# A change to a kernel

A Trainium2 kernel in raw Bass. Each change is traced through the code before it is run; then its result is given, and at the end why.

## The inputs

From the reference program:

~~~python
D_MODEL = 1024
BATCH = 1
SEQ = 256
DEPTH = 1
CHUNK = 64
N_MEM = 256
EPS = 1e-6
SB_HEADS = 8
SB_HEAD_DIM = 64
SB_WIDTH = SB_HEADS * SB_HEAD_DIM
SB_Q_BLOCK = 128
GDN_HEADS = 4
GDN_HEAD_DIM = 128
GDN_WIDTH = GDN_HEADS * GDN_HEAD_DIM
CONV_WIDTH = 4
X_HEADS = 4
X_HEAD_DIM = D_MODEL // X_HEADS
PEER_HEADS = 8
PEER_KEYS = 128
PEER_EXPERTS = PEER_KEYS * PEER_KEYS
PEER_TOPK = 16
PEER_QDIM = 256
PEER_TOKEN_BLOCK = 128
IN_SPLIT_SIZES = (SB_WIDTH, SB_WIDTH, SB_WIDTH, GDN_WIDTH, GDN_WIDTH, GDN_WIDTH, GDN_WIDTH,
                  GDN_HEADS, GDN_HEADS, D_MODEL, D_MODEL)
IN_COLS = 3 * SB_WIDTH + 4 * GDN_WIDTH + 2 * GDN_HEADS + 2 * D_MODEL
DEPTH_2 = 2
D_FF = 2816
NSA_HEADS = 8
NSA_KV_GROUPS = 2
HEAD_DIM = 64
NSA_WIDTH = NSA_HEADS * HEAD_DIM
KV_WIDTH = NSA_KV_GROUPS * HEAD_DIM
CMP_BLOCK = 32
CMP_STRIDE = 16
CMP_HIDDEN = 128
SLC_BLOCK = 64
RATIO = SLC_BLOCK // CMP_STRIDE
SLC_TOP_N = 16
WINDOW = 512
Q_BLOCK = 128
FORCE_BONUS = 1e4
CONV_K = 3
def setup_inputs(seed=0):
    out = dict(first_inputs(seed))
    for name, value in second_inputs(seed + 1).items():
        if name != "x":
            out[name + "_2"] = value
    return out
def setup_inputs(seed=0):
    import zlib
    import numpy as np
    out = dict(_drawn_inputs(seed))
    spreads = {}
    factors = {'g_cross': 3.41,
     'l0_cmp_pe_k_2': 8.0,
     'l1_ffn1_post_g_2': 2.889,
     'l1_w_dec1_2': 8.0,
     'l1_w_dec2_2': 8.0,
     'l1_k_k_2': 2.915,
     'l1_lnx_b_2': 5.228,
     'l1_ffn2_pre_g_2': 3.286,
     'l1_ffn2_post_g_2': 4.484}
    for name, (base, spread) in spreads.items():
        noise = np.random.default_rng([zlib.crc32(name.encode()), seed]).standard_normal(out[name].shape)
        drawn = base * np.exp(spread * noise) if base else spread * noise
        out[name] = __import__('jax').numpy.asarray(drawn.astype(out[name].dtype))
    for name, factor in factors.items():
        out[name] = (out[name] * factor).astype(out[name].dtype)
    return out
~~~

## The kernel

This version passes the check below. Parts that the changes do not touch are left out, as marked.

~~~python
from contextlib import ExitStack
import numpy as np
import concourse.bass as bass
from concourse import mybir
F32 = mybir.dt.float32
F32R = mybir.dt.float32r
U32 = mybir.dt.uint32
ACT = mybir.ActivationFunctionType
ALU = mybir.AluOpType
AX = mybir.AxisListType
P = 128
D = 1024
T = 256
KT = D // P
TB = T // P
# ... lines 16 to 45 left out
CONST_TILES = ["ones", "identity", "head_ones", "upto", "neg_suffix", "neg_ones", "strict", "level0"] + [f"inner{i}" for i in (1, 3, 5)]
# ... lines 47 to 72 left out
def const_tiles():
    s, t = np.arange(P)[:, None], np.arange(P)[None, :]
    tiles = {
        "ones": np.ones((P, P)), "identity": s == t, "head_ones": s // 64 == t // 64,
        "upto": s <= t, "neg_suffix": -1.0 * (s >= t), "neg_ones": -np.ones((P, P)),
# ... lines 78 to 86 left out
    for tb in range(TB):
# ... lines 88 to 99 left out
class Signals:
    def __init__(self, bank):
        self.bank, self.names = bank, {}
    def __getitem__(self, name):
        if name not in self.names:
            self.names[name] = self.bank[len(self.names)]
# ... lines 106 to 113 left out
        self.engine, self.semaphore, self.count = engine, semaphore, 0
    def did(self, instruction):
        instruction.then_inc(self.semaphore, 1)
        self.count += 1
    def settle(self):
        self.engine.wait_ge(self.semaphore, self.count)
class Weights:
    def __init__(self, nc, ctx, dram):
        sb = lambda name, slots, dtype: ctx.enter_context(nc.sbuf_tensor(name, [P, slots, CHUNK], dtype))
# ... lines 123 to 183 left out
class Kernel:
    def __init__(self, nc, ctx, dram):
        self.nc, self.ctx, self.dram = nc, ctx, dram
        self.banks = [[ctx.enter_context(nc.semaphore(f"stage{b}_{i}")) for i in range(56)]
# ... lines 188 to 194 left out
        self.ps = ctx.enter_context(nc.psum_tensor("ps", [P, 8, 512], F32))
        self.consts = self.sbuf(ctx, "consts", len(CONST_ROWS), P)
        self.columns = self.sbuf(ctx, "columns", N_COLUMNS)
        self.x = self.sbuf(ctx, "x_residual", KT, T)
        self.xn = self.sbuf(ctx, "x_normed", KT, T)
        self.late_scale = self.sbuf(ctx, "late_scale", T)
        self.token_scale = self.sbuf(ctx, "token_scale", TB)
    def sbuf(self, ctx, name, *shape, dtype=F32):
        self.tensors += 1
        return ctx.enter_context(self.nc.sbuf_tensor(f"{name}_{self.tensors}", [P, *shape], dtype))
    def pair(self, ctx, name, *shape):
        return Pair(self.sbuf(ctx, f"{name}_high", *shape, dtype=F32R), self.sbuf(ctx, f"{name}_low", *shape, dtype=F32R))
    def const(self, name):
        return self.consts[:, CONST_ROWS.index(name), :]
    def column(self, name, tile):
        at, _ = COLUMN_AT[name]
        return self.columns[:, at + tile:at + tile + 1]
    def eps(self, times=1):
        return self.const("misc")[:, EPS_AT[times]:EPS_AT[times] + 1]
# ... lines 214 to 217 left out
    def stage(self):
        signals = Signals(self.banks[self.stage_number % 2])
# ... lines 220 to 224 left out
        sp.sem_clear(s)
def over(ap, n):
    return ap.unsqueeze(1).broadcast_to([ap.shape[0], n, ap.shape[1]])
# ... lines 228 to 235 stand in the diff
                sp.dma_start(k.consts[:, 0:2, :], k.dram["consts"][:, 0:2, :]).then_inc(S["ones_loaded"], 16)
                sp.dma_start(k.consts[:, MISC, :], k.dram["consts"][:, MISC, :]).then_inc(S["misc_loaded"], 16)
                sp.dma_start(k.columns[:, :], k.dram["columns"]).then_inc(S["columns_loaded"], 16)
# ... lines 239 to 243 left out
            def _(act):
# ... lines 245 to 248 left out
                    act.activation(squares[:, 2 * q:2 * q + 2, :], k.x[:, 2 * q:2 * q + 2, :], ACT.Square)\
                       .then_inc(S["squares_ready"], 1)
                act.wait_ge(S["ones_loaded"], 16)
# ... lines 252 to 258 stand in the diff
            def _(pe):
# ... lines 260 to 268 stand in the diff
                for q in range(1, 4):
                    v.wait_ge(S["squares_ready"], q + 1)
                    own.settle()
                    own.did(v.tensor_tensor(squares[:, 0:2, :], squares[:, 0:2, :], squares[:, 2 * q:2 * q + 2, :], ALU.add))
# ... lines 273 to 284 stand in the diff
    def first(self, q):
        late = self.k.xn[:, 2 * q:2 * q + 2, :]
        self.own.did(self.v.tensor_tensor(late, late, over(self.k.late_scale[:, :], 2), ALU.mult))
    def second(self, q):
        pair = slice(2 * q, 2 * q + 2)
        self.own.settle()
        return self.v.tensor_tensor(self.k.x[:, pair, :], self.k.x[:, pair, :], self.k.xn[:, pair, :], ALU.add)
class FinalGain:
    def __init__(self, k, v, gain):
        self.k, self.v, self.gain = k, v, gain
    def tile(self, t):
        return self.v.tensor_scalar(self.k.xn[:, t, :], self.k.x[:, t, :], self.k.column(self.gain, t), None, ALU.mult)
# ... lines 297 to 301 left out
    tiles, count = k.w.arrived(pe, width), CHUNK // width
# ... lines 303 to 306 left out
        for tb in range(TB):
# ... lines 308 to 310 left out
def feature_tiles(k, pe, bank, moving, tiles):
    for t in range(KT):
        last = product(pe, k.ps[:, bank, 0:T], tiles[:, t, :], moving[:, t, :], start=t == 0, stop=t == KT - 1)
    last.then_inc(k.w.used, 1)
def project_residual(k, parts, gain, after, tokens=None, make=None):
    S, stale = k.stage()
    first = k.w.taken + (make.chunks if make else 0)
    base = 4 if make else 0
    with ExitStack() as ctx:
        squares, root = k.sbuf(ctx, "squares", KT, T), k.sbuf(ctx, "root", TB)
        table_load = k.sbuf(ctx, "table_load", 1)
        with k.nc.Block() as block:
# ... lines 323 to 329 left out
            def _(act):
                if make:
                    make.scalar(act, S)
                act.activation(table_load[:, :], k.const("ones")[:, 0:1], ACT.Sqrt)
                for i in range(KT):
# ... lines 335 to 338 left out
                    act.activation(after.high[:, i, :], k.x[:, i, :], ACT.Copy, scale=k.column(gain, i))\
                       .then_inc(S["high_ready"], 1)
                    if tokens is not None:
                        act.activation(tokens[:, i, :], k.x[:, i, :], ACT.Copy, scale=k.column(gain, i))
                act.wait_ge(S["sums_ready"], 1)
                act.activation(root[:, :], k.ps[:, 4 - base, 0:TB], ACT.Sqrt, bias=k.eps(), scale=1.0 / D)\
                   .then_inc(S["root_ready"], 1)
            @block.tensor
            def _(pe):
# ... lines 348 to 362 left out
                keep_warm(k, pe, 3, base + 1)
                pe.wait_ge(S["most_added"], 1)
                pe.wait_ge(S["squares_ready"], KT)
                for tb in range(TB):
                    for t in (0, KT - 1):
                        last = pe.matmul(k.ps[:, 4 - base, tb:tb + 1], squares[:, t, P * tb:P * tb + P], k.const("ones")[:, 0:1],
                                         start=t == 0, stop=t > 0)
                last.then_inc(S["sums_ready"], 1)
                keep_warm(k, pe, 1, base + 1)
            @block.vector
            def _(v):
# ... lines 374 to 376 left out
                def behind(i):
# ... lines 378 to 386 left out
                    v.scalar_tensor_tensor(after.low[:, i, :], k.x[:, i, :], k.column(gain, i),
# ... lines 388 to 397 left out
                v.reciprocal(k.token_scale[:, :], root[:, :])
class NsaHeads:
# ... lines 400 to 406 left out
    def __init__(self, k, ctx, m):
        sb = lambda name, *shape: k.sbuf(ctx, name, *shape)
        self.k, self.m = k, m
        self.first = k.w.taken
        self.squares, self.scale = sb("squares", KT, T), sb("inverse_rms", 2, T)
        self.by_token, self.table_load = sb("inverse_rms_tokens", TB), sb("table_load", 1)
# ... lines 413 to 423 left out
        h, tb = self.items[i]
# ... lines 425 to 440 left out
    def tensor(self, pe, S):
# ... lines 442 to 496 left out
        def transposes(i):
# ... lines 498 to 501 left out
            for b in range(2):
                for c in range(tb + 1):
                    last = pe.transpose(k.ps[:, 4 + i % 2, P * (2 * b + c):P * (2 * b + c) + P],
                                        self.p[:, i % self.RING, T * b + P * c:T * b + P * c + P], k.const("identity"))
# ... lines 506 to 545 left out
        keep_warm(k, pe, 12, 5)
        for i in range(self.N):
# ... lines 548 to 550 left out
            if i == self.BEHIND:
                keep_warm(k, pe, 4, 1)
                pe.wait_ge(S["cmp_probs_ready"], 1)
                for n in range(TB * NSA_GROUPS):
                    last = pe.transpose(k.ps[:, 2, P * n:P * n + P],
                                        self.c[:, NSA_REP * n:NSA_REP * n + NSA_REP, :].rearrange("p j n -> p (j n)"),
                                        k.const("identity"))
# ... lines 558 to 562 left out
    def scalar(self, act, S):
# ... lines 564 to 578 left out
        act.wait_ge(front["sum_ready"], 1)
# ... lines 580 to 629 left out
    def vector(self, v, S, own):
# ... lines 631 to 655 left out
        def inverses(i):
            v.wait_ge(S["totals"], i + 1)
            v.reciprocal(total[:, i, :], total[:, i, :]).then_inc(S["inverses"], 1)
# ... lines 659 to 686 left out
        def compressed_gated():
# ... lines 688 to 692 left out
            own.did(v.reciprocal(c_total[:, :], c_total[:, :]))
# ... lines 694 to 716 left out
        for t in range(KT):
            last = v.tensor_scalar(m["w_g"][:, t, :], m["w_g"][:, t, :], k.column(self.gain, t), None, ALU.mult)
# ... lines 719 to 722 left out
        own.did(v.reciprocal(self.scale[:, 1, :], self.scale[:, 0, :]))
        own.settle()
        by_column = self.scale[:, 1, :]
        for tb in range(TB):
            v.tensor_tensor_reduce(out=self.scale[:, 0, P * tb:P * tb + P], in0=self.scale[:, 1, P * tb:P * tb + P],
                                   in1=k.const("identity"), scale=1.0, scalar=0.0, op0=ALU.mult, op1=ALU.add,
# ... lines 729 to 790 left out
class RwkvNorm:
# ... lines 792 to 794 left out
    def __init__(self, k, ctx, m, parts):
        self.k, self.m, self.parts = k, m, parts
        sb = lambda name, *shape: k.sbuf(ctx, name, *shape)
        self.squares, self.spread = sb("head_squares", KT, T), sb("spread", RW_HEADS, RW_DIM)
# ... lines 799 to 803 left out
    def bank(self, q):
        return self.k.ps[:, q, :].rearrange("p (k n) -> p k n", k=2)
    def tensor(self, pe, S):
        k, y = self.k, self.k.xn
# ... lines 808 to 825 left out
    def scalar(self, act, S):
        k, m, y, norm = self.k, self.m, self.k.xn, self.norm
        for q in range(4):
            pair = slice(2 * q, 2 * q + 2)
            act.wait_ge(S["centred"], q + 1)
            act.activation(self.squares[:, pair, :], self.bank(q), ACT.Square).then_inc(S["head_squares"], 1)
        act.wait_ge(S["square_sums"], 1)
        act.activation(norm[0:RW_HEADS, 0, :], k.ps[0:RW_HEADS, 4, 0:T], ACT.Sqrt, bias=k.eps(640)[0:RW_HEADS, :],
                       scale=1.0 / RW_DIM).then_inc(S["head_roots"], 1)
        for t in range(KT):
            act.activation(m["bonus"][:, t, :], m["bonus"][:, t, :], ACT.Identity, bias=k.column("l1_lnx_b_2", t))\
# ... lines 837 to 841 left out
    def vector(self, v, S, own):
        k, m, y, norm = self.k, self.m, self.k.xn, self.norm
        v.scalar_tensor_tensor(self.centre[:, :], k.const("head_ones"), -1.0 / RW_DIM, k.const("identity"),
# ... lines 845 to 848 left out
        v.reciprocal(norm[0:RW_HEADS, 1, :], norm[0:RW_HEADS, 0, :]).then_inc(S["inverses"], 1)
        def scaled(q):
            v.wait_ge(S["spread_out"], q + 1)
            for t in (2 * q, 2 * q + 1):
                own.did(v.tensor_scalar(y[:, t, :], self.bank(q)[:, t % 2, :], k.column("l1_lnx_g_2", t), None, ALU.mult))
            own.settle()
            pair = slice(2 * q, 2 * q + 2)
            v.tensor_tensor(y[:, pair, :], y[:, pair, :], self.bank(4 + q), ALU.mult).then_inc(S["scaled"], 1)
# ... lines 857 to 877 left out
        low(2)
        gated(3)
        low(3)
def project_late(k, gain, parts, make, banks=(0, 1, 2, 3), sum_bank=4):
# ... lines 882 to 889 stand in the diff
                clear(sp, stale)
                make.load(sp, S)
                k.w.load_ahead(sp, first, KT - 1)
            @block.scalar
            def _(act):
                if make.roots_first:
                    act.activation(table_load[:, :], k.const("ones")[:, 0:1], ACT.Sqrt)
                make.scalar(act, S)
                if not make.roots_first:
                    act.activation(table_load[:, :], k.const("ones")[:, 0:1], ACT.Sqrt)
                k.w.round_high(act, first)
                for i in range(KT):
                    act.wait_ge(k.w.used, first + i + 1)
                    act.activation(squares[:, i, :], k.ps[:, banks[i % 4], 0:T], ACT.Square).then_inc(S["squares_ready"], 1)
# ... lines 904 to 910 stand in the diff
                make.tensor(pe, S)
                first_three = [k.w.arrived(pe) for _ in range(3)]
                for n, t in enumerate(make.order):
                    pe.wait_ge(S["parts_ready"], make.ready(n))
                    for i, tiles in enumerate(first_three):
                        last = product(pe, k.ps[:, banks[i], 0:T], tiles[:, t, :], parts[:, t, :],
                                       start=n == 0, stop=n == KT - 1)
                        if n == KT - 1:
                            last.then_inc(k.w.used, 1)
                for i in range(3, KT):
                    if i >= 4:
# ... lines 922 to 932 stand in the diff
                make.vector(v, S, own)
                k.w.split_low(v, first)
                for i in range(KT):
                    v.wait_ge(S["squares_ready"], i + 1)
                    v.tensor_scalar(k.xn[:, i, :], k.ps[:, banks[i % 4], 0:T], k.column(gain, i), None, ALU.mult)\
# ... lines 938 to 942 left out
                            own.did(ins)
                        else:
                            ins.then_inc(S["most_added"], 1)
# ... lines 946 to 952 stand in the diff
    CONV, QK, COPIED, Z, ALL = 12, 20, 24, 28, 44
    BA_BEFORE, BA_CHUNKS = 4, 4
    BA_LAST = BA_BEFORE + BA_CHUNKS - 1
# ... lines 956 to 963 left out
    with k.nc.Block() as block:
# ... lines 965 to 972 left out
        def _(pe):
            first_three = [k.w.arrived(pe) for _ in range(3)]
            for t in range(KT):
                pe.wait_ge(S["parts_ready"], t + 1)
                for bank, tiles in enumerate(first_three):
                    last = product(pe, k.ps[:, bank, 0:T], tiles[:, t, :], m["parts"][:, t, :], start=t == 0,
# ... lines 979 to 981 left out
            for i in range(3, ALL):
                if i == MEM_SUM:
                    pe.wait_ge(S["mem_added"], 3)
                    pe.matmul(k.ps[:, 7, 0:T], k.const("ones"), sq[:, 0, :], start=True, stop=True)\
                      .then_inc(S["mem_sum"], 1)
                if BA_BEFORE <= i <= BA_LAST:
                    pe.wait_ge(S["small_loaded"], 32)
                    tb, half = (i - BA_BEFORE) // 2, (i - BA_BEFORE) % 2
                    for t in range(4 * half, 4 * half + 4):
                        last = pe.matmul(k.ps[:, 6, 8 * tb:8 * tb + 8], k.xn[:, t, P * tb:P * tb + P],
# ... lines 992 to 1003 left out
                if i == SUMS_AFTER:
# ... lines 1005 to 1008 left out
                    for t in range(KT):
                        pe.matmul(norm_bank(t), k.const("ones"), sq[:, t, :], start=True, stop=True)\
                          .then_inc(S["sums"], 1)
        @block.vector
        def _(v):
# ... lines 1014 to 1025 left out
            def convolve(i):
                own.settle()
                for j in range(CONV_TAPS):
# ... lines 1029 to 1031 left out
                    x, g = m["conv_in"][:, tile, j:j + T], k.column("gdn_conv", CONV_TAPS * tile + j)
# ... lines 1033 to 1041 left out
            def normalise(i):
# ... lines 1043 to 1050 left out
                if 0 <= t < KT:
                    v.wait_ge(S["roots"], 1)
                    own.did(v.reciprocal(sq[:, t, :], sq[:, t, :]))
# ... lines 1054 to 1056 left out
            def mem_norm(i):
                if i == MEM_SCALE:
                    v.wait_ge(S["mem_root"], 1)
                    own.did(v.reciprocal(mem_scale[:, 1, :], mem_scale[:, 0, :]))
                t = i - MEM_TILES
                if 0 <= t < KT:
                    if t == 0:
                        own.settle()
                    v.scalar_tensor_tensor(mem[:, t, :], mem[:, t, :], k.column("g_mem", t), mem_scale[:, 1, :],
# ... lines 1066 to 1072 left out
            def normed(t):
                v.scalar_tensor_tensor(k.xn[:, t, :], k.x[:, t, :], k.column("g_mix", t), k.late_scale[:, :],
                                       ALU.mult, ALU.mult).then_inc(S["normed"], 1)
            normed(0)
            for t in range(KT):
# ... lines 1078 to 1080 left out
                v.tensor_tensor(m["parts"].low[:, t, :], k.xn[:, t, :], m["parts"].high[:, t, :].bitcast(F32),
# ... lines 1082 to 1103 left out
        def _(act):
            a = m["decay"]
            for t in range(KT):
                act.wait_ge(S["normed"], t + 1)
                act.activation(m["parts"].high[:, t, :], k.xn[:, t, :], ACT.Copy).then_inc(S["high_ready"], 1)
            k.w.round_high(act, first)
            for i in range(COPIED):
# ... lines 1111 to 1120 left out
                if i == MEM_SUM:
                    act.wait_ge(S["mem_sum"], 1)
                    act.activation(mem_scale[:, 0, :], k.ps[:, 7, 0:T], ACT.Sqrt, bias=k.eps(), scale=1.0 / D)\
# ... lines 1124 to 1129 left out
                if i == BA_LAST + 1:
# ... lines 1131 to 1135 left out
                    act.activation(a[:, 2], a[:, 2], ACT.Ln, bias=1.0).then_inc(S["softplus_log"], 1)
# ... lines 1137 to 1150 left out
            for i in range(Z, ALL):
# ... lines 1152 to 1155 left out
                if i == SUMS_AFTER + 1:
                    act.wait_ge(S["eps_added"], KT)
                    act.activation(sq[:, :, :], sq[:, :, :], ACT.Sqrt).then_inc(S["roots"], 1)
# ... lines 1159 to 1166 left out
def stick_breaking(k, m):
    S, stale = k.stage()
    H, SEG, SKEW = SB_HEADS, 3 * P, 3
    first = k.w.taken
    with ExitStack() as ctx:
        z = k.sbuf(ctx, "z_scaled", H, SEG)
        w = k.sbuf(ctx, "softplus", H, SEG)
        a = m["conv_in"][:, :, :].rearrange("p c n -> p (c n)")[:, 0:H * SEG].rearrange("p (h n) -> p h n", h=H)
        mask = k.sbuf(ctx, "segment_mask", SEG)
        table_load = k.sbuf(ctx, "table_load", 1)
        def half(h):
            return slice(64 * (h % 2), 64 * (h % 2) + 64)
        with k.nc.Block() as block:
# ... lines 1180 to 1184 left out
            def _(pe):
# ... lines 1186 to 1202 left out
                keep_warm(k, pe, 8, 6)
# ... lines 1204 to 1219 left out
            def _(act):
# ... lines 1221 to 1223 left out
                act.activation(table_load[:, :], k.const("ones")[:, 0:1], ACT.Exp)
# ... lines 1225 to 1228 left out
                for h in range(H):
                    act.wait_ge(S["exps"], h + 1)
                    act.activation(w[:, h, :], w[:, h, :], ACT.Ln, bias=1.0).then_inc(S["log_ready"], 1)
# ... lines 1232 to 1335 left out
    for bank in (1, 4):
        own.did(v.memset(k.ps[:, bank:bank + 2, 0:64 * size], 0.0))
    own.settle()
def level0(k, v, own, S, lt, u, g):
# ... lines 1340 to 1343 left out
    v.tensor_tensor(u[:, g, :, :], u[:, g, :, :], over(k.const("identity"), size), ALU.add).then_inc(S["level0"], 1)
def invert_vector(k, v, S, x, u, pc, groups, negative=False):
# ... lines 1346 to 1374 left out
def gdn_chunks(k, m):
    S, stale = k.stage()
    H = GDN_HEADS
    q, kk, vv = (lambda h: m["qkv"][:, h, :]), (lambda h: m["qkv"][:, 4 + h, :]), (lambda h: m["qkv"][:, 8 + h, :])
    with ExitStack() as ctx:
        sb = lambda name, *shape: k.sbuf(ctx, name, *shape)
# ... lines 1381 to 1385 left out
        tail, bias = sb("exp_to_end_columns", 2, H), sb("not_upto", P)
# ... lines 1387 to 1508 left out
                        v.tensor_scalar(wide_g[:, tb, h, :], k.const("ones"), m["decay"][:, 1, tb, h:h + 1],
                                        None, ALU.mult)
                        last = v.tensor_scalar(wide_b[:, tb, h, :], k.const("ones"),
                                               m["beta"][:, tb, h:h + 1], None, ALU.mult)
# ... lines 1513 to 1561 left out
class MergedBranches:
# ... lines 1563 to 1565 left out
        sb, H = (lambda name, *shape: k.sbuf(ctx, name, *shape)), GDN_HEADS
        self.part, self.squares = sb("gated", 2, 2, T), sb("head_squares", H, T)
        self.norm, self.spread, self.select = sb("norms", 2, T), sb("spread", H, P), sb("select", 2 * H - 1)
        self.table_load = sb("table_load", 1)
# ... lines 1570 to 1577 left out
        for i, tiles in enumerate(first_three):
# ... lines 1579 to 1608 left out
    def vector(self, v, S, own):
        k, m, o, H, merged, first = self.k, self.m, self.m["o_gdn"], GDN_HEADS, self.merged, self.first
        bank = lambda i: k.ps[:, i % 4, :].rearrange("p (b n) -> p b n", b=2)
        gates = m["gates"][:, :, :].rearrange("p (b i) n -> p b i n", b=2)
        own.did(v.memset(self.select[:, :], 0.0))
        own.did(v.tensor_copy(self.spread[0:H, :, :], k.const("identity")[0:H, 0:H].unsqueeze(2).broadcast_to([H, H, P])))
# ... lines 1615 to 1617 left out
        v.reciprocal(self.norm[0:H, 1, :], self.norm[0:H, 0, :]).then_inc(S["inverses"], 1)
# ... lines 1619 to 1647 left out
        for i in range(KT):
# ... lines 1649 to 1651 left out
            v.tensor_tensor(self.part[:, i % 2, :, :], gates[:, :, i, :], bank(i), ALU.mult).then_inc(S["tile_gated"], 1)
# ... lines 1653 to 1659 left out
    def scalar(self, act, S):
# ... lines 1661 to 1673 left out
        for i in range(KT):
            k.w.round_high(act, first + min(i + 2, KT))
            act.wait_ge(S["tile_merged"], i + 1)
            act.activation(self.merged.high[:, i, :], k.xn[:, i, :], ACT.Copy).then_inc(S["merged_high"], 1)
def token_mixer(k, mem, mem_parts, parts):
    with ExitStack() as ctx:
        sb = lambda name, *shape: k.sbuf(ctx, name, *shape)
# ... lines 1681 to 1699 left out
class CrossHeads:
# ... lines 1701 to 1706 left out
        self.table_load = k.sbuf(ctx, "table_load", 1)
# ... lines 1708 to 1801 left out
    def vector(self, v, S, own):
# ... lines 1803 to 1809 left out
        def probs(i):
            v.wait_ge(S["exps_ready"], i + 1)
            v.reciprocal(total[:, i:i + 1], total[:, i:i + 1]).then_inc(S["inverses"], 1)
# ... lines 1813 to 1869 left out
        sb = lambda name, *shape, dtype=F32: k.sbuf(ctx, name, *shape, dtype=dtype)
# ... lines 1871 to 1882 left out
def peer_experts(k, ctx, parts):
    S, stale = k.stage()
# ... lines 1885 to 1889 left out
    sb = lambda name, *shape, dtype=F32: k.sbuf(ctx, name, *shape, dtype=dtype)
# ... lines 1891 to 1901 left out
    with k.nc.Block() as block:
# ... lines 1903 to 1912 left out
        def _(pe):
# ... lines 1914 to 1921 left out
            for n in range(N):
# ... lines 1923 to 1929 left out
                if n == 2:
                    for i in range(4):
                        for t in range(4):
                            last = pe.transpose(k.ps[:, 4 + i, P * t:P * t + P],
                                                k.xn[:, 4 * (i % 2) + t, P * (i // 2):P * (i // 2) + P],
                                                k.const("identity"))
                        last.then_inc(S["transposed"], 1)
            key_scores(N - 1)
            def total_to_features(tb):
                for half in range(2):
                    pe.wait_ge(S["totals_out"], 2 * tb + half + 1)
                    for t in range(4):
                        at = P * (4 * half + t)
                        last = pe.transpose(k.ps[:, 4 + 2 * tb + half, P * t:P * t + P], totals[:, tb, at:at + P],
                                            k.const("identity"))
                    last.then_inc(S["features_ready"], 1)
            pe.wait_ge(S["scores_out"], N)
            for i in range(SLOTS_ALL):
# ... lines 1948 to 1951 left out
                pe.wait_ge(S["diagonals"], i + 1)
# ... lines 1953 to 1961 left out
            for tb in range(TB):
                for half in range(2):
                    pe.wait_ge(S["x_squares"], 2 * tb + half + 1)
                    for t in range(4 * half, 4 * half + 4):
                        pe.matmul(k.ps[:, X_SUM, P * tb:P * tb + P], k.const("ones"), x_squares[:, t, tb, :],
                                  start=t == 0, stop=t == KT - 1)
        @block.scalar
        def _(act):
# ... lines 1970 to 2005 left out
            for g, group in enumerate(groups):
# ... lines 2007 to 2022 left out
                for n in group:
# ... lines 2024 to 2026 left out
                    act.activation(diagonal[:, n % DIAGONALS, :], k.const("identity"), ACT.Copy, scale=weights[:, n:n + 1])\
                       .then_inc(S["diagonals"], 1)
# ... lines 2029 to 2053 left out
        def _(v):
# ... lines 2055 to 2093 left out
            def gates_of(j):
                v.wait_ge(S["gate_exps"], j + 1)
                own.did(v.reciprocal(route.total[:, j, :], route.total[:, j, :]))
# ... lines 2097 to 2136 left out
def late_parts_tensor(k, pe, S, parts, squares, sum_bank, warm=6):
    keep_warm(k, pe, warm, 3)
    first_three = [k.w.arrived(pe) for _ in range(3)]
    def sums(q):
        pe.wait_ge(S["squares_ready"], q + 1)
        for t in (2 * q, 2 * q + 1):
            last = pe.matmul(k.ps[:, sum_bank, 0:T], k.const("ones"), squares[:, t, :], start=t == 0, stop=t == KT - 1)
        return last
    for t in range(KT):
        if t in (2, 4, 6):
            sums(t // 2 - 1)
        if t == 6:
            sums(3).then_inc(S["sum_ready"], 1)
        pe.wait_ge(S["parts_ready"], t + 1)
        for bank, tiles in enumerate(first_three):
            last = product(pe, k.ps[:, bank, 0:T], tiles[:, t, :], parts[:, t, :], start=t == 0, stop=t == KT - 1)
            if t == KT - 1:
                last.then_inc(k.w.used, 1)
def late_parts_scalar(k, act, S, src, gain, parts, squares):
    for q in range(4):
        act.wait_ge(S["x_ready"], q + 1)
        for t in (2 * q, 2 * q + 1):
            act.activation(parts.high[:, t, :], src[:, t, :], ACT.Copy, scale=k.column(gain, t)).then_inc(S["high_ready"], 1)
        act.activation(squares[:, 2 * q:2 * q + 2, :], src[:, 2 * q:2 * q + 2, :], ACT.Square).then_inc(S["squares_ready"], 1)
def late_parts_vector(k, v, S, src, gain, parts, update):
    update.first(0)
    update.second(0).then_inc(S["x_ready"], 1)
    for q in range(4):
        if q < 3:
            update.first(q + 1)
        for t in (2 * q, 2 * q + 1):
            v.wait_ge(S["high_ready"], t + 1)
            v.scalar_tensor_tensor(parts.low[:, t, :], src[:, t, :], k.column(gain, t), parts.high[:, t, :].bitcast(F32),
# ... lines 2170 to 2172 left out
def ffn(k, name, final=None):
    S, stale = k.stage()
    first = k.w.taken
    pre, post = f"{name}_pre_g_2", f"{name}_post_g_2"
    def up_done(f):
        return first + 2 * (f + 1) + max(f - 1, 0)
    with ExitStack() as ctx:
        sb = lambda name, *shape: k.sbuf(ctx, name, *shape)
# ... lines 2181 to 2187 stand in the diff
        acc = k.ps[:, 4:8, :].rearrange("p b (two n) -> p (b two) n", two=2)
        with k.nc.Block() as block:
            @block.sync
            def _(sp):
                clear(sp, stale)
# ... lines 2193 to 2203 stand in the diff
                    moving = h_parts[:, f % 2, :]
                    for o in range(KT):
                        for n, (w, m) in enumerate(((tiles.high, moving.high), (tiles.high, moving.low),
                                                    (tiles.low, moving.high))):
                            last = pe.matmul(acc[:, o, :], w[:, o, :], m, start=f == n == 0 and o % 2 == 0,
                                             stop=f == FT - 1 and n == 2, skip_group_check=True)
# ... lines 2210 to 2213 left out
                for f in range(1, FT):
                    if f >= 2:
                        pe.wait_ge(S["hidden_ready"], f - 1)
                    for b in range(2):
                        if f > 1 or b:
                            feature_tiles(k, pe, 2 * (f % 2) + b, x_parts, k.w.arrived(pe))
# ... lines 2220 to 2229 stand in the diff
                if final:
                    act.activation(own_scale[:, 0, :], k.ps[:, X_SUM, 0:T], ACT.Sqrt, bias=k.eps(), scale=1.0 / D)\
                       .then_inc(S["own_root"], 1)
                k.w.round_high(act, first)
                if final:
                    act.wait_ge(S["mean_ready"], 1)
                    act.activation(scale[:, 0, :], scale[:, 1, :], ACT.Sqrt).then_inc(S["root_ready"], 1)
                else:
                    act.wait_ge(S["sum_ready"], 1)
                    act.activation(scale[:, 0, :], k.ps[:, 4, 0:T], ACT.Sqrt, bias=k.eps(), scale=1.0 / D)\
                       .then_inc(S["root_ready"], 1)
                act.activation(table_load[:, :], k.const("ones")[:, 0:1], ACT.Silu)
                k.w.round_high(act, first + 1)
                for f in range(FT):
                    act.wait_ge(S["gate_scaled"], f + 1)
                    act.activation(gate[:, f % 2, :], gate[:, f % 2, :], ACT.Silu).then_inc(S["gate_ready"], 1)
                    if f == FT - 1:
                        act.activation(table_load[:, :], k.const("ones")[:, 0:1], ACT.Sqrt)
                    k.w.round_high(act, up_done(f + 1) if f + 1 < FT else first + 3 * FT - 1)
                for b in range(4):
                    if b < 3:
                        act.wait_ge(S["pairs_done"], b + 1)
                    else:
                        act.wait_ge(k.w.used, first + 3 * FT)
                    act.activation(squares[:, 2 * b:2 * b + 2, :], acc[:, 2 * b:2 * b + 2, :], ACT.Square)\
                       .then_inc(S["squares_ready"], 1)
                if final:
                    act.wait_ge(S["x_scaled"], 4)
# ... lines 2258 to 2266 stand in the diff
                own = Steps(v, S["vector_steps"])
                late_parts_vector(k, v, S, src, pre, x_parts, FinalGain(k, v, final) if final else LateBranch(k, v, own))
                if final:
                    v.wait_ge(S["own_root"], 1)
                    own.did(v.tensor_scalar(scale[:, 0, :], k.ps[:, X_SUM, 0:T], EPS / D, EPS * EPS, ALU.mult, ALU.add))
                k.w.split_low(v, first)
                if final:
                    own.settle()
                    v.wait_ge(S["sum_ready"], 1)
                    v.scalar_tensor_tensor(scale[:, 1, :], k.ps[:, 4, 0:T], 1.0 / D, scale[:, 0, :], ALU.mult, ALU.add)\
                     .then_inc(S["mean_ready"], 1)
                v.wait_ge(S["root_ready"], 1)
                own.did(v.reciprocal(scale[:, 1, :], scale[:, 0, :]))
                own.settle()
                for f in range(FT):
# ... lines 2282 to 2304 left out
                    if final and f == 1:
                        v.wait_ge(S["own_root"], 1)
                        v.reciprocal(own_scale[:, 1, :], own_scale[:, 0, :]).then_inc(S["own_scale"], 1)
# ... lines 2308 to 2310 left out
                own.settle()
                v.wait_ge(S["squares_ready"], 7)
                own.did(v.tensor_tensor(squares[:, 0:2, :], squares[:, 0:2, :], squares[:, 4:6, :], ALU.add))
                own.settle()
# ... lines 2315 to 2324 stand in the diff
                    pool.wait_ge(S["own_scale"], 1)
                    for q in range(4):
                        pair = slice(2 * q, 2 * q + 2)
                        pool.tensor_tensor(k.x[:, pair, :], k.xn[:, pair, :], over(own_scale[:, 1, :], 2), ALU.mult)\
                            .then_inc(S["x_scaled"], 1)
def nsa_mixer(k):
    with ExitStack() as ctx:
        sb = lambda name, *shape: k.sbuf(ctx, name, *shape)
# ... lines 2333 to 2337 left out
        project_late(k, "l0_mix_post_g_2", m["parts"], NsaHeads(k, ctx, m), banks=(6, 7, 2, 3))
def short_conv(k, v, own, m, z, copied, step):
# ... lines 2340 to 2344 left out
    elif step <= CONV2_TAPS:
        tap = step - 1
        own.settle()
        for i in range(4):
            w, x, y = k.column("l0_conv_w_2", CONV2_TAPS * i + tap), z[:, i, tap:tap + T], o[:, 4 + i, :]
            if tap == 0:
                own.did(v.tensor_scalar(y, x, w, k.column("l0_conv_b_2", i), ALU.mult, ALU.add))
# ... lines 2352 to 2357 left out
def rwkv_mixer(k):
    with ExitStack() as ctx:
        sb = lambda name, *shape: k.sbuf(ctx, name, *shape)
        m = {"v_tok": sb("v_tok", TB, D), "g": sb("rwkv_g", KT, T), "bonus": sb("bonus", KT, T),
             "ar": sb("a_and_r", KT, TB, 2, P), "bk": sb("b_and_k", 2, KT, T), "carry": sb("carry", KT)}
        m |= {"a": m["bk"][:, 0, :, :], "k": m["bk"][:, 1, :, :], "r": m["ar"][:, :, :, 1, :]}
        with ExitStack() as early:
            eb = lambda name, *shape: k.sbuf(early, name, *shape)
# ... lines 2366 to 2371 left out
        with ExitStack() as late:
            parts = k.pair(late, "moving", KT, T)
            project_late(k, "l1_mix_post_g_2", parts, RwkvNorm(k, late, m, parts), banks=(0, 1, 4, 5), sum_bank=2)
def make_spread(k, v, spread):
    return v.tensor_copy(spread[0:RW_HEADS, :, :], k.const("identity")[0:RW_HEADS, 0:RW_HEADS].unsqueeze(2)
                         .broadcast_to([RW_HEADS, RW_HEADS, RW_DIM]))
def rwkv_project(k, m):
    S, stale = k.stage()
# ... lines 2380 to 2390 left out
    with ExitStack() as ctx:
        sb = lambda name, *shape: k.sbuf(ctx, name, *shape)
        h = sb("h_shifted", KT, T + 1)
        down = [sb("w_dec1", KT, LORA), sb("w_g1", KT, GATE_LORA), sb("w_a1", KT, LORA)]
        w_dec_a, w_g = sb("w_dec2_a2", D), sb("w_g2", D)
# ... lines 2396 to 2402 left out
        root, scale = hidden[:, 0, :], hidden[:, 1, :]
        norm, inverse_norm = hidden[0:H2, 0, :], hidden[0:H2, 1, :]
        squares = down[0][:, :, :].rearrange("p k n -> p (k n)").rearrange("p (i n) -> p i n", i=2)
        rk = w_dec_a[:, :].rearrange("p (i n) -> p i n", i=4)
        spread = w_g[:, :].rearrange("p (h n) -> p h n", n=RW_DIM)
        delta = run = inverse = k.xn
        spare = k.late_scale[:, 0:5 * KT].rearrange("p (c k) -> p c k", k=KT)
# ... lines 2410 to 2413 left out
        two = lambda bank: k.ps[:, bank, :].rearrange("p (k n) -> p k n", k=2)
        moving = lambda c: mix[c // KT % 2]
        with k.nc.Block() as block:
# ... lines 2417 to 2424 left out
            def _(pe):
# ... lines 2426 to 2471 left out
                def values_by_tokens(q):
                    pe.wait_ge(S["bonus_made"], q + 1)
                    for tb in range(TB):
                        for t in (2 * q, 2 * q + 1):
                            at = T * tb + P * (t % 2)
                            last = pe.transpose(k.ps[:, 4 + q, at:at + P], m["v"][:, t, P * tb:P * tb + P],
                                                k.const("identity"))
                    last.then_inc(S["values_turned"], 1)
                for t in range(KT):
                    pe.wait_ge(S["squares_ready"], t // 2 + 1)
                    last = pe.matmul(k.ps[:, 7, 0:T], k.const("ones"), branch_squares[:, t, :], start=t == 0, stop=t == KT - 1)
                last.then_inc(S["sum_ready"], 1)
                keep_warm(k, pe, 12, 6)
# ... lines 2485 to 2517 left out
                for i, src in enumerate((m["a"], m["k"])):
                    if i:
                        pe.wait_ge(S["k_done"], 1)
                    for half in range(2):
                        for t in range(4):
                            last = pe.transpose(k.ps[:, 2 * i + half, P * t:P * t + P], src[:, 4 * half + t, 0:P],
                                                k.const("identity"))
# ... lines 2525 to 2527 left out
            def _(act):
# ... lines 2529 to 2534 left out
                act.wait_ge(S["sum_ready"], 1)
                act.activation(root, k.ps[:, 7, 0:T], ACT.Sqrt, bias=k.eps(), scale=1.0 / D).then_inc(S["root_ready"], 1)
# ... lines 2537 to 2544 left out
                def head_root(half):
                    act.wait_ge(S["norms"], half + 1)
                    act.activation(norm, norm, ACT.Sqrt).then_inc(S["roots"], 1)
                def lora_out(n):
                    for t in range(KT):
                        act.wait_ge(S["lora_ready"], KT * n + t + 1)
                        src = k.ps[:, 4 + (KT * n + t) % 3, 0:T]
                        if n == 0:
                            ins = act.activation(m["sig"][:, t, :], src, ACT.Sigmoid, bias=k.column("l1_w0_2", t))
                        elif n == 2:
                            ins = act.activation(m["a"][:, t, :], src, ACT.Sigmoid, bias=k.column("l1_a0_2", t))
# ... lines 2556 to 2561 left out
                for c in range(END):
# ... lines 2563 to 2585 left out
                    if c in (11, 12):
# ... lines 2587 to 2590 left out
                        for t in range(4 * (c - 11), 4 * (c - 11) + 4):
                            act.activation(gate[:, t, :], m["a"][:, t, :], ACT.Identity, scale=k.column("l1_k_a_2", t),
                                           bias=ungated[:, t:t + 1]).then_inc(S["gate_ready"], 1)
# ... lines 2594 to 2613 left out
            def _(v):
# ... lines 2615 to 2647 left out
                            own.did(v.tensor_tensor_scan(run[:, t, b], k.const("ones"), m["sig"][:, t, b], 0.0,
                                                         ALU.mult, ALU.add))
# ... lines 2650 to 2680 left out
                def inverses(half):
                    v.wait_ge(S["roots"], half + 1)
                    if half:
                        v.wait_ge(S["spread_out"], 2)
                    v.reciprocal(inverse_norm, norm).then_inc(S["inverses"], 1)
# ... lines 2686 to 2731 left out
                v.wait_ge(S["sum_ready"], 1)
# ... lines 2733 to 2811 left out
        sb = lambda name, *shape: k.sbuf(ctx, name, *shape)
# ... lines 2813 to 2819 left out
        for tb in range(TB):
            rwkv_chunk(k, m, tb)
def rwkv_chunk(k, m, tb):
    S, stale = k.stage()
# ... lines 2824 to 2833 left out
    with k.nc.Block() as block:
# ... lines 2835 to 2838 left out
        def _(pe):
# ... lines 2840 to 2848 left out
            for j in range(KT):
                pair = k.ps[:, 6 + j // 4, P * (j % 4):P * (j % 4) + P]
                if tb:
                    pe.matmul(pair, m["ar"][:, j, tb, 0, :], m["state"][:, j, :], start=True, stop=False,
                              skip_group_check=True)
# ... lines 2854 to 2860 left out
            for j in range(KT):
                pair = k.ps[:, 6 + j // 4, P * (j % 4):P * (j % 4) + P]
                if tb:
                    pe.matmul(pair, m["state"][:, j, :], m["ar"][:, j, tb, 1, :], start=True, stop=False,
                              skip_group_check=True)
# ... lines 2866 to 2913 left out
        def _(pool):
            for g in range(GROUPS):
                pool.tensor_copy(u[:, g, :, :], over(k.const("identity"), 4)).then_inc(S["identities"], 1)
# ... lines 2917 to 2948 left out
    S, stale = k.stage()
# ... lines 2950 to 3001 left out
    for name, tiles in COLUMNS:
# ... lines 3003 to 3066 left out
~~~

## The check

Each version is built for the chip and then run in the instruction-level simulator with its race detector on. The run must end, and the outputs must be finite and agree with the reference within bounds. A version can fail by a data race, a semaphore race, a deadlock, NaN or inf, wrong values, a read of memory that it has not written, or a refusal by the build. The simulator fills memory that was never written with NaN and refuses most reads of bytes that still belong to an earlier tile.

## Change 1, to the kernel above

~~~diff
--- before.py
+++ after.py
@@ -228,8 +228,8 @@
 def load_and_norm(k, mem):
     S, stale = k.stage()
     with ExitStack() as ctx:
-        squares, root = k.sbuf(ctx, "squares", KT, T), k.sbuf(ctx, "root", T)
-        table_load = k.sbuf(ctx, "table_load", 1)
+        squares, table_load = k.sbuf(ctx, "squares", KT, T), k.sbuf(ctx, "table_load", 1)
+        roots, diagonals = k.sbuf(ctx, "token_roots", 2, TB), k.sbuf(ctx, "root_diagonals", TB, P)
         with k.nc.Block() as block:
             @block.sync
             def _(sp):
@@ -252,7 +252,7 @@
                 act.wait_ge(S["misc_loaded"], 16)
                 act.activation(table_load[:, :], k.const("ones")[:, 0:1], ACT.Sqrt)
                 act.wait_ge(S["sum_ready"], 1)
-                act.activation(root[:, :], k.ps[:, 7, 0:T], ACT.Sqrt, bias=k.eps(), scale=1.0 / D)\
+                act.activation(roots[:, 0, :], k.ps[:, 7, 0:TB], ACT.Sqrt, bias=k.eps(), scale=1.0 / D)\
                    .then_inc(S["root_ready"], 1)
                 k.w.round_high(act, -1)
             @block.tensor
@@ -260,9 +260,10 @@
                 pe.wait_ge(S["ones_loaded"], 16)
                 keep_warm(k, pe, 5, 0)
                 pe.wait_ge(S["added"], 1)
-                pe.matmul(k.ps[:, 7, 0:T], k.const("ones"), squares[:, 0, :], start=True, stop=True)\
-                  .then_inc(S["sum_ready"], 1)
-                keep_warm(k, pe, 6, 0)
+                token_sums(k, pe, 7, squares[:, 0, :], True, True).then_inc(S["sum_ready"], 1)
+                keep_warm(k, pe, 1, 0)
+                spread_tokens(k, pe, S, 6, diagonals)
+                keep_warm(k, pe, 3, 0)
             @block.vector
             def _(v):
                 own = Steps(v, S["vector_steps"])
@@ -273,12 +274,30 @@
                 own.settle()
                 v.tensor_tensor(squares[:, 0, :], squares[:, 0, :], squares[:, 1, :], ALU.add).then_inc(S["added"], 1)
                 v.wait_ge(S["root_ready"], 1)
-                v.reciprocal(k.late_scale[:, :], root[:, :])
+                inverse_diagonals(k, v, own, S, roots, diagonals)
+                v.wait_ge(S["scale_spread"], 1)
+                v.tensor_copy(k.late_scale[:, :], k.ps[:, 6, 0:T])
                 k.w.split_low(v, -1)
 def keep_warm(k, pe, n, bank):
     for _ in range(n):
         pe.matmul(k.ps[:, bank, 0:T], k.const("identity"), k.consts[:, 0:2, :].rearrange("p a n -> p (a n)"),
                   start=True, stop=True)
+def token_sums(k, pe, bank, tile, start, stop):
+    for tb in range(TB):
+        last = pe.matmul(k.ps[:, bank, tb:tb + 1], tile[:, P * tb:P * tb + P], k.const("ones")[:, 0:1],
+                         start=start and tb == 0, stop=stop, skip_group_check=True)
+    return last
+def inverse_diagonals(k, v, own, S, roots, diagonals):
+    own.did(v.reciprocal(roots[:, 1, :], roots[:, 0, :]))
+    own.settle()
+    for tb in range(TB):
+        v.tensor_scalar(diagonals[:, tb, :], k.const("identity"), roots[:, 1, tb:tb + 1], None, ALU.mult)\
+         .then_inc(S["diagonals_ready"], 1)
+def spread_tokens(k, pe, S, bank, diagonals):
+    for tb in range(TB):
+        pe.wait_ge(S["diagonals_ready"], tb + 1)
+        last = pe.matmul(k.ps[:, bank, P * tb:P * tb + P], k.const("ones"), diagonals[:, tb, :], start=True, stop=True)
+    last.then_inc(S["scale_spread"], 1)
 class LateBranch:
     def __init__(self, k, v, own):
         self.k, self.v, self.own = k, v, own
@@ -882,8 +901,8 @@
     S, stale = k.stage()
     first = k.w.taken + make.chunks
     with ExitStack() as ctx:
-        squares, root = k.sbuf(ctx, "squares", KT, T), k.sbuf(ctx, "root", T)
-        table_load = k.sbuf(ctx, "table_load", 1)
+        squares, table_load = k.sbuf(ctx, "squares", KT, T), k.sbuf(ctx, "table_load", 1)
+        roots, diagonals = k.sbuf(ctx, "token_roots", 2, TB), k.sbuf(ctx, "root_diagonals", TB, P)
         with k.nc.Block() as block:
             @block.sync
             def _(sp):
@@ -904,7 +923,7 @@
                     if i < KT - 1:
                         k.w.round_high(act, first + i + 1)
                 act.wait_ge(S["sum_ready"], 1)
-                act.activation(root[:, :], k.ps[:, sum_bank, 0:T], ACT.Sqrt, bias=k.eps(), scale=1.0 / D)\
+                act.activation(roots[:, 0, :], k.ps[:, sum_bank, 0:TB], ACT.Sqrt, bias=k.eps(), scale=1.0 / D)\
                    .then_inc(S["root_ready"], 1)
             @block.tensor
             def _(pe):
@@ -922,11 +941,12 @@
                         pe.wait_ge(S["tile_out"], i - 3)
                     feature_tiles(k, pe, banks[i % 4], parts, k.w.arrived(pe))
                 pe.wait_ge(S["most_added"], 1)
-                pe.matmul(k.ps[:, sum_bank, 0:T], k.const("ones"), squares[:, 0, :], start=True, stop=False)
+                token_sums(k, pe, sum_bank, squares[:, 0, :], True, False)
                 pe.wait_ge(S["squares_ready"], KT)
-                pe.matmul(k.ps[:, sum_bank, 0:T], k.const("ones"), squares[:, KT - 1, :], start=False, stop=True)\
-                  .then_inc(S["sum_ready"], 1)
-                keep_warm(k, pe, 5, banks[0])
+                token_sums(k, pe, sum_bank, squares[:, KT - 1, :], False, True).then_inc(S["sum_ready"], 1)
+                keep_warm(k, pe, 1, banks[0])
+                spread_tokens(k, pe, S, sum_bank, diagonals)
+                keep_warm(k, pe, 2, banks[0])
             @block.vector
             def _(v):
                 own = Steps(v, S["vector_steps"])
@@ -946,7 +966,9 @@
                     if i < KT - 1:
                         k.w.split_low(v, first + i + 1)
                 v.wait_ge(S["root_ready"], 1)
-                v.reciprocal(k.late_scale[:, :], root[:, :])
+                inverse_diagonals(k, v, own, S, roots, diagonals)
+                v.wait_ge(S["scale_spread"], 1)
+                v.tensor_copy(k.late_scale[:, :], k.ps[:, sum_bank, 0:T])
 def project_in(k, m, mem, mem_parts):
     S, stale = k.stage()
     first = k.w.taken
@@ -2181,7 +2203,7 @@
         x_parts, h_parts = k.pair(ctx, "moving", KT, T), k.pair(ctx, "hidden", 2, T)
         gate, up, hidden = sb("gate", 2, T), sb("up", 2, T), sb("hidden_full", 2, T)
         squares, scale = sb("squares", KT, T), sb("inverse_rms", 2, T)
-        table_load = sb("table_load", 1)
+        roots, diagonals, table_load = sb("token_roots", 2, TB), sb("root_diagonals", TB, P), sb("table_load", 1)
         if final:
             own_scale = sb("own_inverse_rms", 2, T)
         src = k.xn if final else k.x
@@ -2193,11 +2215,6 @@
                 k.w.load_ahead(sp, first, 3 * FT - 1)
             @block.tensor
             def _(pe):
-                def ones_sum(bank, tiles, start, stop):
-                    for i in range(tiles.shape[1]):
-                        last = pe.matmul(k.ps[:, bank, 0:T], k.const("ones"), tiles[:, i, :], start=start and i == 0,
-                                         stop=stop and i == tiles.shape[1] - 1)
-                    return last
                 def down(f):
                     tiles = k.w.arrived(pe)
                     pe.wait_ge(S["hidden_ready"], f + 1)
@@ -2220,10 +2237,13 @@
                     down(f - 1)
                 down(FT - 1)
                 pe.wait_ge(S["squares_ready"], 8)
-                ones_sum(0, squares[:, 6:8, :], True, False)
+                token_sums(k, pe, 0, squares[:, 6, :], True, False)
+                token_sums(k, pe, 0, squares[:, 7, :], False, False)
                 pe.wait_ge(S["most_added"], 1)
-                ones_sum(0, squares[:, 0:1, :], False, True).then_inc(S["sum_ready"], 1)
-                keep_warm(k, pe, 5, 1)
+                token_sums(k, pe, 0, squares[:, 0, :], False, True).then_inc(S["sum_ready"], 1)
+                keep_warm(k, pe, 1, 1)
+                spread_tokens(k, pe, S, 0, diagonals)
+                keep_warm(k, pe, 2, 1)
             @block.scalar
             def _(act):
                 late_parts_scalar(k, act, S, src, pre, x_parts, squares)
@@ -2258,9 +2278,9 @@
                 for t in (6, 7):
                     act.activation(k.xn[:, t, :], acc[:, t, :], ACT.Copy, scale=k.column(post, t))
                 act.wait_ge(S["sum_ready"], 2)
-                act.activation(scale[:, 0, :], k.ps[:, 0, 0:T], ACT.Sqrt, bias=k.eps(4), scale=4.0 / D)\
+                act.activation(roots[:, 0, :], k.ps[:, 0, 0:TB], ACT.Sqrt, bias=k.eps(4), scale=4.0 / D)\
                    .then_inc(S["root_ready"], 1)
-                for t in (4, 5):
+                for t in (5, 4, 3):
                     act.activation(k.xn[:, t, :], acc[:, t, :], ACT.Copy, scale=k.column(post, t))
             @block.vector
             def _(v):
@@ -2315,10 +2335,13 @@
                 v.tensor_tensor(squares[:, 0, :], squares[:, 0, :], squares[:, 1, :], ALU.add).then_inc(S["most_added"], 1)
                 if final:
                     v.wait_ge(S["x_scaled"], 4)
-                for t in range(4):
+                for t in range(2):
                     v.tensor_scalar(k.xn[:, t, :], acc[:, t, :], k.column(post, t), None, ALU.mult)
                 v.wait_ge(S["root_ready"], 2)
-                v.reciprocal(k.late_scale[:, :], scale[:, 0, :])
+                inverse_diagonals(k, v, own, S, roots, diagonals)
+                v.tensor_scalar(k.xn[:, 2, :], acc[:, 2, :], k.column(post, 2), None, ALU.mult)
+                v.wait_ge(S["scale_spread"], 1)
+                v.tensor_copy(k.late_scale[:, :], k.ps[:, 0, 0:T])
             @block.gpsimd
             def _(pool):
                 if final:
~~~

### Trace

1. The hunks in order.
- `load_and_norm`: `root` [P,T] is replaced by `roots` [P,2,TB] and `diagonals` [P,TB,P].
- Its scalar Sqrt reads `ps[:, 7, 0:TB]` into `roots[:, 0, :]`.
- Its tensor block: `token_sums` into bank 7, `spread_tokens` into bank 6, `keep_warm` on bank 0.
- Its vector block: `inverse_diagonals`, a wait on `scale_spread`, a copy of bank 6 into `late_scale`. Three helpers are added, with new semaphores `diagonals_ready` and `scale_spread`.
- `project_late`: the same buffers; sums, Sqrt, spread and copy all use `sum_bank` (4 for NSA, 2 for RWKV).
- `ffn`: the same buffers; `ones_sum` is removed; sums and spread use bank 0; scalar evacuates `acc` tiles (5, 4, 3); vector evacuates 0, 1, then 2 after `inverse_diagonals`.

2. The arithmetic. With TB = 2, `token_sums` computes `tile[:, P*tb:P*tb+P].T @ ones[:, 0:1]`, so `ps[p, bank, tb]` is the sum over features for token 128·tb+p. `diagonals[k, tb, n]` = identity[k,n]·inv[k,tb]. The spread `ones.T @ diagonals[:, tb, :]` gives inv[n,tb] at column 128·tb+n on every partition, the layout `late_scale` had. Bias and scale of each Sqrt are unchanged. `identity` is row 1 of `CONST_TILES`, inside the DMA `k.consts[:, 0:2, :]` that raises `ones_loaded`. Vector reads it after `root_ready`, and scalar raises that only after `act.wait_ge(S["ones_loaded"], 16)`.

3. Written-bits. Does `start=start and tb == 0` lose column 1? The Trainium skill, page "PSUM — Partial Sum Buffer", states that a first matmul clears the bits of the whole bank on the written quadrants, and that a later one overwrites where the bit is clear and adds where it is set. In `ffn`, tile 6, tb 0 clears bank 0 and writes column 0; tb 1 finds column 1 clear and overwrites. Tiles 7 and 0 add to both columns. The page warns against a second first-matmul in an open group; only one `start=True` falls in each sum, and the `keep_warm` banks differ. In the spread, tb 1's `start=True` clears bits only, the data of columns 0:128 stays, and nothing accumulates afterwards. The sums cover the same tiles as before.

4. New semaphores. Per stage `diagonals_ready` goes 0→1→2 from vector only, and PE waits for 1 and 2. `scale_spread` goes 0→1 on the last matmul; the same page says matmuls complete in program order, so it covers both spread matmuls. Each stage gains two names in a bank of `range(56)`; the names of `make` are left out, so no total can be formed. `own.did(reciprocal)` then `own.settle()` orders the pointer-scalar read of `roots[:, 1, tb:tb + 1]`. No cycle arises: sum_ready → root_ready → diagonals_ready → scale_spread runs one way.

5. `load_and_norm`. Bank 7 is written by PE and read by scalar after `sum_ready`. Bank 6 is written by PE and read by vector after `scale_spread`; the trailing `keep_warm(k, pe, 3, 0)` stays on bank 0. `late_scale` is next read in another stage.

6. `project_late`, reuse of `sum_bank`. Can the spread overwrite the sums while scalar reads them? Sqrt raises `root_ready` on completion, vector waits for it, then raises `diagonals_ready`, which PE waits for; the chain closes it. The vector copy of bank 4 (or 2) runs beside `keep_warm` on `banks[0]` = 6 (or 0), a different bank. Tile banks (6,7,2,3) and (0,1,4,5) exclude the sum bank.

7. `ffn`, bank 0. `sum_ready` reaches 1 in `late_parts_tensor` and 2 after the last `token_sums`. `root_ready` reaches 1 from the early Sqrt and 2 from the late one; vector waits for 2. The removed `ones_sum` held no waits; `squares_ready` 8 and `most_added` 1 remain. The spread into bank 0 follows the same chain as step 6, and `keep_warm` uses bank 1.

8. `ffn`, banks of `acc`. `acc = k.ps[:, 4:8, :]` rearranged with `two=2` puts tile t in bank 4 + t//2: tiles 0,1 in bank 4; 2,3 in bank 5; 4,5 in bank 6; 6,7 in bank 7. Before the change vector read banks 4 and 5 and scalar read banks 6 and 7, so the engines never shared a bank. Now scalar reads tile 3 and vector reads tile 2, both in bank 5, over all 128 partitions. All eight tiles of `k.xn` are still written once: 0,1,2 by vector and 3 to 7 by scalar.

9. Is anything ordering the two reads of bank 5? Scalar's stream after the Sqrt that raises `root_ready` to 2 is `for t in (5, 4, 3)`: three copies with no wait and no increment, and these are its last instructions. Vector's stream after `v.wait_ge(S["root_ready"], 2)` is the reciprocal, `own.settle()`, two `tensor_scalar` diagonals, then `v.tensor_scalar(k.xn[:, 2, :], acc[:, 2, :], ...)`. Its last knowledge of scalar is `root_ready` 2, which precedes the read of tile 3. The next wait, `scale_spread`, comes after the read of tile 2 and stems from PE. Scalar waits on nothing from vector after `sum_ready` 2, which rests on `most_added`, raised before vector's evacuations. Neither read is ordered before the other.

10. Does read against read count? The page "PSUM — Partial Sum Buffer" states that any two different engines on one bank and quadrant at once raise the collision error, a ScalarE read with a VectorE read included and at disjoint columns too, and that colliding readers mostly get wrong data. Tile 2 is columns 0:256 and tile 3 columns 256:512 of bank 5, so the pair fits this case. Both streams start from the same event: scalar reaches tile 3 as its third copy, vector reaches tile 2 as its fourth instruction. The order (5, 4, 3) delays the scalar read but gives no guarantee, and the two windows lie close together.

11. Remaining neighbours. Vector's tiles 0,1 (bank 4) follow its wait `squares_ready` 7, after scalar's Square of bank 4 (count 5). Scalar's Square of bank 5 (count 6) also precedes vector's tile 2. In the final `ffn`, scalar's writes of `xn` follow `act.wait_ge(S["x_scaled"], 4)`, so tile 3 does not overrun the GpSimd read. Operands are legal: one PSUM input per vector instruction, fp32 throughout, and the one-column matmul has N = 1. Space grows by about 1 KiB per partition in `ffn` and by 16 bytes elsewhere; the total cannot be formed.

12. Weighing. Values, written-bits and semaphore counts hold in all three stages. One fault stands: the scalar read of `acc[:, 3, :]` and the vector read of `acc[:, 2, :]` share PSUM bank 5 with no semaphore between them, on every call of `ffn`. The lack of ordering is certain; whether the detector reports a read against a read at disjoint columns is less so. The forecast is a data race in the form of a PSUM bank conflict, with a pass as the second possibility.

Verdict before the run: it fails with a data race (chance of passing: 35 in 100).

### Result

The version failed with a data race.

~~~text
PsumBankConflict: PSUM bank conflict (core 0): DVE READ(ps) and the earlier Activation READ(ps) both use PSUM bank 5, partitions 0-31, and nothing orders them: the earlier instruction is Activation instruction #1152 and engine DVE is only synchronized with Activation instructions through #1149.
Prior Instruction I-14056 : ACT Activation out=[dt.float32@x_normed_4_set+768:[[2048, 128], [1, 256]]] in=[dt.float32@ps_set+2816:[[4096, 128], [1, 256]], 0, dt.float32@columns_2_set+100:[[305, 128], [1, 1]], 0] func=ActivationFunctionType.Copy 
Current Instruction I-14500 : DVE TensorScalarPtr out=[dt.float32@x_normed_4_set+512:[[2048, 128], [1, 256]]] in=[dt.float32@ps_set+2560:[[4096, 128], [1, 256]], dt.float32@columns_2_set+99:[[305, 128], [1, 1]]] op0=AluOpType.mult reverse0=False op1=AluOpType.bypass reverse1=False apply_transpose=False is_tensor_scalar_addr=False is_scalar_tensor_tensor=False is_tensor_tensor_scan=False negate_second_output=False 
~~~

## Trying a fix

Step 9 found it. Offset 2816 of Activation #1152 is `acc[:, 3, :]`, and 2560 of the DVE read is `acc[:, 2, :]`, both in bank 5. DVE knows Activation only through #1149, the Sqrt three instructions earlier. Giving vector both tiles puts bank 5 under one engine.

~~~diff
--- before.py
+++ after.py
@@ -2281,5 +2281,5 @@
                 act.activation(roots[:, 0, :], k.ps[:, 0, 0:TB], ACT.Sqrt, bias=k.eps(4), scale=4.0 / D)\
                    .then_inc(S["root_ready"], 1)
-                for t in (5, 4, 3):
+                for t in (5, 4):
                     act.activation(k.xn[:, t, :], acc[:, t, :], ACT.Copy, scale=k.column(post, t))
             @block.vector
@@ -2340,5 +2340,6 @@
                 v.wait_ge(S["root_ready"], 2)
                 inverse_diagonals(k, v, own, S, roots, diagonals)
-                v.tensor_scalar(k.xn[:, 2, :], acc[:, 2, :], k.column(post, 2), None, ALU.mult)
+                for t in (2, 3):
+                    v.tensor_scalar(k.xn[:, t, :], acc[:, t, :], k.column(post, t), None, ALU.mult)
                 v.wait_ge(S["scale_spread"], 1)
                 v.tensor_copy(k.late_scale[:, :], k.ps[:, 0, 0:T])
~~~

Vector now evacuates tiles 0 to 3 from banks 4 and 5, scalar tiles 4 to 7 from banks 6 and 7, as in the passing kernel. Each tile of `k.xn` is still written once, and no semaphore or buffer changes. The `x_scaled` wait still precedes vector's write of tile 3. The remaining risk is a fault in a later stage that the first one hid, in `project_late` or in the spread, where the trace found none. Chance of passing: 90 in 100.

The patched version passed the check.

The run confirms that bank 5 was the fault the check met; the patched version was not run on a chip. The patch cures it by handing the evacuation of tile 3 back to vector; the rest of the change stays. The cause's "under one engine" holds for the evacuation alone, since scalar's Square also reads bank 5, earlier and ordered. A semaphore from scalar's tile 3 copy to vector's tile 2 read would also mend it.

## Why change 1 failed

The rule is in the message and in the Trainium skill, page "PSUM — Partial Sum Buffer": two engines on one bank and quadrant must be ordered, even two readers of disjoint columns. Before the change vector evacuated both tiles of the bank, behind `squares_ready` 7, which covers scalar's Square of it.

A chip is exposed too: the page reports the collision error and wrong read data when such reads overlap; whether these two overlap in time is not run.

The trace in hindsight. The forecast was right. Steps 8 and 9 decided it. One phrase of step 8 is false: "the engines never shared a bank". Scalar's Square reads banks 4 to 7 and vector read banks 4 and 5; they were shared but ordered by `squares_ready` 7, as step 11 shows for its neighbours. The doubt of step 12 is settled: the detector reports read against read at disjoint columns. Step 2 took the row of `identity` from `CONST_TILES`, while `const` indexes `CONST_ROWS`, whose definition is not printed; step 4 left the semaphore total open on unprinted names. The patched version keeps those lines and passes, so neither fails the check. No second fault showed.

To carry over. When a change redistributes the evacuation of PSUM tiles between ScalarE and VectorE, map each tile to its bank; where two engines access one bank on the same quadrants, find the chain of semaphores that orders the accesses, even for two reads of disjoint columns.
